# A change to a kernel

A Trainium2 kernel in Tile for eight cores. Each change is traced through the code before it is run; then its result is given, and at the end why.

## The inputs

From the reference program:

~~~python
D_MODEL = 2048
BATCH = 1
SEQ = 256
DEPTH = 1
CHUNK = 64
N_BRANCH = 4
BRANCH_WIDTH = D_MODEL // 2
POOL_WIDTH = BRANCH_WIDTH
POOL_WINDOWS = (2, 4, 8, 16)
POOL_GROUP = POOL_WIDTH // len(POOL_WINDOWS)
SSD_INNER = BRANCH_WIDTH
SSD_HEADDIM = 64
SSD_HEADS = SSD_INNER // SSD_HEADDIM
SSD_STATE = 128
SSD_GROUPS = 4
SSD_HPG = SSD_HEADS // SSD_GROUPS
SSD_CONV = 4
SSD_CONV_DIM = SSD_INNER + 2 * SSD_GROUPS * SSD_STATE
SSD_NORM_GROUPS = SSD_GROUPS
HGRN_KDIM = 128
HGRN_HEADS = BRANCH_WIDTH // HGRN_KDIM
HGRN_VDIM = BRANCH_WIDTH // HGRN_HEADS
HGRN_KEY_WIDTH = HGRN_HEADS * HGRN_KDIM
HGRN_VAL_WIDTH = HGRN_HEADS * HGRN_VDIM
MEM_TOKENS = 256
MEM_HEADS = 4
MEM_WIDTH = BRANCH_WIDTH
MEM_HEAD_DIM = MEM_WIDTH // MEM_HEADS
IN_SPLITS = (POOL_WIDTH, SSD_INNER, SSD_CONV_DIM, SSD_HEADS,
             HGRN_KEY_WIDTH, HGRN_KEY_WIDTH, HGRN_VAL_WIDTH, HGRN_VAL_WIDTH,
             MEM_WIDTH, N_BRANCH * D_MODEL)
IN_COLS = sum(IN_SPLITS)
N_EXPERTS = 64
~~~

The reference program's inputs, by name, type and shape, before any split over the cores:

~~~text
x: bfloat16 [1, 256, 2048]
mem: bfloat16 [1, 256, 2048]
w_in: bfloat16 [1, 2048, 17424]
conv_w: bfloat16 [1, 4, 2048]
conv_b: bfloat16 [1, 2048]
dt_bias: bfloat16 [1, 16]
a_log: bfloat16 [1, 16]
d_skip: bfloat16 [1, 16]
ssd_norm: bfloat16 [1, 1024]
pool_w: bfloat16 [1, 4, 256, 256]
pool_scale: bfloat16 [1, 1024]
hgrn_lb: bfloat16 [1, 1024]
hgrn_norm: bfloat16 [1, 128]
w_mem_kv: bfloat16 [1, 2048, 2048]
w_branch: bfloat16 [1, 4, 1024, 2048]
w_o: bfloat16 [1, 2048, 2048]
ln1_g: bfloat16 [1, 2048]
ln1_b: bfloat16 [1, 2048]
w_router: bfloat16 [1, 2048, 64]
router_bias: bfloat16 [1, 64]
w_exp_gate: bfloat16 [1, 64, 2048, 256]
w_exp_up: bfloat16 [1, 64, 2048, 256]
w_exp_down: bfloat16 [1, 64, 256, 2048]
w_sh_gate: bfloat16 [1, 2048, 256]
w_sh_up: bfloat16 [1, 2048, 256]
w_sh_down: bfloat16 [1, 256, 2048]
ln2_g: bfloat16 [1, 2048]
ln2_b: bfloat16 [1, 2048]
~~~

## The kernel

This version passes the check below. Parts that the changes do not touch are left out, as marked.

~~~python
import numpy as np
import concourse.bass as bass
from concourse import mybir
F32 = mybir.dt.float32
F16 = mybir.dt.float16
BF = mybir.dt.bfloat16
U8 = mybir.dt.uint8
ACT = mybir.ActivationFunctionType
ALU = mybir.AluOpType
AX = mybir.AxisListType
GROUPS = [list(range(8))]
CORES = ("core_a", "core_b", "hbm")
ALPHA = 2.0 ** 0.25
EPS = 1e-5
LEVELS = (128, 64, 32, 16, 8, 4)
CAP = 64
INFLIGHT = 2
def input_shard_spec():
    return {
        "w_branch": (None, None, None, CORES),
        "w_o": (None, CORES, None),
        "w_exp_gate": (None, CORES, None, None),
        "w_exp_up": (None, CORES, None, None),
        "w_exp_down": (None, CORES, None, None),
        "w_sh_gate": (None, None, CORES),
        "w_sh_up": (None, None, CORES),
        "w_sh_down": (None, CORES, None),
    }
def _bf16(a):
    import ml_dtypes
    return a.astype(ml_dtypes.bfloat16)
def _consts(nc):
    c = {}
    eye = np.eye(128, dtype=np.float32)
    c["idb"] = nc.inline_tensor(_bf16(eye), name="c_idb")
    c["idh"] = nc.inline_tensor(eye.astype(np.float16), name="c_idh")
    s = np.arange(128)[:, None]
    t = np.arange(128)[None, :]
    masks = []
    for m in LEVELS[1:]:
        same = (s // (2 * m)) == (t // (2 * m))
        masks.append(same & ((s // m) % 2 == 0) & ((t // m) % 2 == 1))
    masks.append(((s // 4) == (t // 4)) & (s <= t))
    mk = np.stack(masks, 1).astype(np.uint8)
# ... lines 45 to 52 left out
    st[:, 1, :] = 1.0
    c["strict"] = nc.inline_tensor(_bf16(st), name="c_strict")
    A = np.zeros((4, 128, 2, 256), np.float32)
    for gi, w in enumerate((2, 4, 8, 16)):
        M = np.zeros((256, 256), np.float32)
        for l in range(256):
            lo = max(l + 1 - w, 0)
            M[lo:l + 1, l] = 1.0 / (l + 1 - lo)
            M[l, l] -= 1.0
        A[gi] = M.reshape(2, 128, 256).transpose(1, 0, 2)
    c["poolA"] = nc.inline_tensor(A.astype(np.float16), name="c_poolA")
    io = np.broadcast_to(np.arange(CAP, dtype=np.float32)[None, :], (128, CAP)).copy()
    c["iota"] = nc.inline_tensor(io, name="c_iota")
    return c
def kernel(tc, ins, outs):
    nc = tc.nc
    C = _consts(nc)
    pid = nc.partition_id()
    V, S, G, T = nc.vector, nc.scalar, nc.gpsimd, nc.tensor
    out = outs[0][0]
    with tc.manual_schedule(engines={mybir.EngineType.PE}), tc.sbuf_pool(name="cst", bufs=1) as cp, tc.sbuf_pool(name="wts", bufs=12) as wp, \
            tc.sbuf_pool(name="act", bufs=1) as ap, \
            tc.psum_pool(name="pb", bufs=6) as pb, tc.psum_pool(name="pbig", bufs=2) as pbig:
        def bank(dt=F32, cols=512):
            return pb.tile([128, cols], dt, name="bank")
        def wslot():
            return wp.tile([128, 4160], BF, name="w")
        S.preload_act_table_set("natural_log_exp_and_others")
        big = []
        def after(a, b, sync=True):
            tc.add_manual_dep(a.ins, b.ins.name,
                              mybir.DependencyInfo(mybir.DependencyClass.Sync if sync else mybir.DependencyClass.NoSync,
                                                   mybir.DependencyReason.DATA), reason="order")
        def bigload(out_, in_):
            ins_ = nc.sync.dma_start(out=out_, in_=in_)
            if len(big) >= INFLIGHT:
                after(ins_, big[-INFLIGHT])
            big.append(ins_)
            return ins_
        def load3(src, a, tag=None):
            w = wslot() if tag is None else ap.tile([128, 4096], BF, name="wx", tag=tag)
            v = w[:, 0:4096].rearrange("p (a c) -> p a c", a=a)
            bigload(v, src)
            return v
        zb = cp.tile([128, 128], BF, name="zb")
        V.memset(zb[:], 0.0)
        ZR = zb[:].unsqueeze(1).broadcast_to([128, 4, 128])
        def warm(n):
            jk = pbig.tile([128, 512], F32, name="py")
            for i in range(n):
                T.matmul(jk[:], zb[:], ZR, start=True, stop=True)
        idb = cp.tile([128, 128], BF, name="idb")
        nc.scalar.dma_start(out=idb[:], in_=C["idb"][:])
        x_sb = wslot()[:, 0:4096].rearrange("p (t d) -> p t d", t=2)
        xr = ins["x"][0].rearrange("(t p) d -> p t d", p=128)
        for h in range(2):
            bigload(x_sb[:, :, h * 1024:(h + 1) * 1024], xr[:, :, h * 1024:(h + 1) * 1024])
        w_in = ins["w_in"][0]
        wir = w_in.rearrange("(k p) c -> p k c", p=128)
        col0 = pid * 1024 + (pid // 4) * 16
        wA = []
        for i in range(4):
            w = wslot()
            wv = w[:].rearrange("p (k c) -> p k c", k=4)
            if i == 0:
                for hk in range(2):
                    bigload(wv[:, 2 * hk:2 * hk + 2], wir[:, 2 * hk:2 * hk + 2, bass.ds(col0, 1040)])
            else:
                bigload(wv, wir[:, i * 4:(i + 1) * 4, bass.ds(col0, 1040)])
            wA.append(wv)
        m_sb = wslot()[:, 0:4096].rearrange("p (t d) -> p t d", t=2)
        bigload(m_sb, ins["mem"][0].rearrange("(t p) d -> p t d", p=128))
        head = pid // 2
        wkr = ins["w_mem_kv"][0].rearrange("(k p) c -> p k c", p=128)
        w_k = load3(wkr[:, :, bass.ds(head * 256, 256)], 16)
        n_wv = len(big)
        w_v = load3(wkr[:, :, bass.ds(head * 256 + 1024, 256)], 16)
        w_q = load3(wir[:, :, bass.ds(head * 256 + 8208, 256)], 16)
        n_g0 = len(big)
        w_g = [load3(wir[:, :, bass.ds(pid * 256 + 9232 + n * 2048, 256)], 16) for n in range(4)]
        wr = cp.tile([128, 16, 64], BF, name="wr")
        bigload(wr[:], ins["w_router"][0].rearrange("(k p) c -> p k c", p=128))
        pws = wslot()
        pwt = pws[:, 0:2048].rearrange("p (g j c) -> p g j c", g=4, j=2)
        bigload(pwt.rearrange("p g j c -> p (g j) c"), ins["pool_w"][0].rearrange("g (j p) c -> p (g j) c", p=128))
        wshg = pws[:, 2048:3072].rearrange("p (w k c) -> p w k c", w=2, k=16)
        bigload(wshg[:, 0], ins["w_sh_gate"][0].rearrange("(p k) c -> p k c", p=128))
        bigload(wshg[:, 1], ins["w_sh_up"][0].rearrange("(p k) c -> p k c", p=128))
        wsh = cp.tile([128, 2, 16, 32], BF, name="wsh")
        wbr = ins["w_branch"][0].rearrange("n (k p) c -> p (n k) c", p=128)
        n_wb = len(big)
        w_b = [None, load3(wbr[:, 16:32, :], 16)]
        w_b[0] = load3(wbr[:, 0:16, :], 16)
        w_o = load3(ins["w_o"][0].rearrange("(k p) c -> p k c", p=128), 2)
        def cload(name, shape, dt, src):
            t = cp.tile(shape, dt, name=name)
            G.dma_start(out=t[:], in_=src)
            return t
        prm = cp.tile([96, 128], BF, name="prm")
# ... lines 152 to 158 left out
        cwr = ins["conv_w"][0]
        G.dma_start(out=prm[80:84, :], in_=cwr[:, bass.ds(pid * 128, 128)])
        G.dma_start(out=prm[84:88, :], in_=cwr[:, bass.ds(pid * 128 + 1024, 128)])
        G.dma_start(out=prm[88:89, :], in_=ins["conv_b"][:, bass.ds(pid * 128, 128)])
        G.dma_start(out=prm[89:90, :], in_=ins["conv_b"][:, bass.ds(pid * 128 + 1024, 128)])
        G.dma_start(out=prm[90:91, :], in_=ins["hgrn_norm"][:, :])
        idh = cload("idh", [128, 128], F16, C["idh"][:])
        f32c = cload("f32c", [128, 3, 128], F32, C["f32c"][:])
        U32, ONE32, NEG = f32c[:, 0, :], f32c[:, 1, :], f32c[:, 2, :]
        masks = cload("masks", [128, 6, 128], U8, C["masks"][:])
        strict = cload("strict", [128, 2, 128], BF, C["strict"][:])
        poolA = cload("poolA", [128, 2, 256], F16, C["poolA"][bass.ds(head, 1)].rearrange("o p t c -> p (o t) c"))
        iota = cload("iota", [128, CAP], F32, C["iota"][:])
        hp = cp.tile([128, 3, 2], BF, name="hp")
        G.dma_start(out=hp[:, 0, :], in_=ins["dt_bias"][0, bass.ds(pid * 2, 2)].partition_broadcast(128))
        G.dma_start(out=hp[:, 1, :], in_=ins["a_log"][0, bass.ds(pid * 2, 2)].partition_broadcast(128))
        dsk = cp.tile([128, 1], BF, name="dsk")
        for h in range(2):
            G.dma_start(out=dsk[h * 64:(h + 1) * 64, :],
                        in_=ins["d_skip"][0, bass.ds(pid * 2 + h, 1)].partition_broadcast(64))
        rb = cp.tile([32, 64], BF, name="rb")
        G.dma_start(out=rb[:], in_=ins["router_bias"][0, :].partition_broadcast(32))
        eps = cp.tile([128, 1], F32, name="eps")
        V.memset(eps[:], EPS)
        one = cp.tile([128, 1], F32, name="one")
        V.memset(one[:], 1.0)
        xT = ap.tile([128, 16, 256], BF, name="xT", tag="B0")
        mT = ap.tile([128, 16, 256], BF, name="mT", tag="B1")
        def sigm(dst, src):
            S.activation(dst, src, ACT.Exp, scale=-1.0)
            S.activation(dst, dst, ACT.Ln, bias=one[0:dst.shape[0], 0:1])
            S.activation(dst, dst, ACT.Exp, scale=-1.0)
        def transpose_in(src, dst, nb=4):
            for q in range(4):
                ps = bank(BF, 1024)
                pv = ps[:].rearrange("p (k t) -> p k t", k=4)
                for k in range(4):
                    for t in range(2):
                        T.transpose(pv[:, k, t * 128:(t + 1) * 128], src[:, t, (q * 4 + k) * 128:(q * 4 + k + 1) * 128], idb[:])
                if q % 2 == 0:
                    V.tensor_copy(dst[:, q * 4:q * 4 + 4, :], pv)
                else:
                    S.copy(dst[:, q * 4:q * 4 + 4, :], pv)
        accs = [bank() for _ in range(4)]
        dtpt = pbig.tile([128, 512], F32, name="py")
        dtp = dtpt[:]
        for b in [x_[:] for x_ in accs] + [dtp]:
            T.matmul(b, zb[:], ZR, start=True, stop=False, skip_group_check=True)
        transpose_in(x_sb, xT, 1)
        a_src = ap.tile([128, 8, 264], F16, name="a_src", tag="AS")
        a_rx = ap.tile([128, 8, 264], F16, name="a_rx", tag="AR")
        for i in range(4):
            if i == 3:
                prp = pbig.tile([128, 1024], BF, name="py")
                T.transpose(prp[:, 0:96], prm[:], idb[0:96, 0:96])
                par = cp.tile([128, 96], F32, name="par")
                V.tensor_copy(par[:], prp[:, 0:96])
                PSC, L1G, L1B, L2G, L2B, SSN = par[:, 0:8], par[:, 8:24], par[:, 24:40], par[:, 40:56], par[:, 56:72], par[:, 72:80]
                CWX, CWB, CBX, CBB, HGN = par[:, 80:84], par[:, 84:88], par[:, 88:89], par[:, 89:90], par[:, 90:91]
                ncb = cp.tile([128, 2], F32, name="ncb")
                V.tensor_scalar(ncb[:], par[:, 88:90], -1.0, None, ALU.mult)
                dg = ap.tile([128, 2, 4, 128], BF, name="dg", tag="h1")
                for j in (4, 5, 6, 7, 0, 1, 2, 3):
                    V.tensor_scalar(dg[:, j // 4, j % 4, :], idb[:], par[:, 80 + j:81 + j], None, ALU.mult)
            for k in range(4):
                kt = i * 4 + k
                last = kt == 15
                for ct in range(8):
                    T.matmul(accs[ct // 2][:, (ct % 2) * 256:(ct % 2) * 256 + 256], wA[i][:, k, ct * 128:(ct + 1) * 128],
                             xT[:, kt, :], start=False, stop=last, skip_group_check=True)
                for t in range(2):
                    T.matmul(dtp[:, t * 16:(t + 1) * 16], xT[:, kt, t * 128:(t + 1) * 128], wA[i][:, k, 1024:1040],
                             start=False, stop=last, skip_group_check=True)
        for b in range(4):
            o = a_src[:, 2 * b:2 * b + 2, 0:256]
            i_ = accs[b][:].rearrange("p (s c) -> p s c", s=2)
            if b % 2 == 0:
                V.tensor_copy(o, i_)
            else:
                S.copy(o, i_)
        a_done = V.tensor_copy(a_src[:, :, 256:264].bitcast(F32).rearrange("p s (t h) -> p s t h", t=2),
                      dtp[:, 0:32].rearrange("p (t s h) -> p s t h", t=2, h=2))
        with tc.collective(replica_groups=GROUPS, shared_outs=[a_rx[:]], sems=1) as cc:
            n = cc.remote_dma_broadcast_einops(a_rx[:].bitcast(F32), a_src[:].bitcast(F32), remote_sem=cc.sems[0], rearrange="R p S f -> S p R f")
            cc.wait_inc(cc.sems[0], n, acquire=[a_rx[:]])
        after(big[n_wv], a_done)
        U_, Z_, XS_, BC_, Q_, F_, I_, GG_ = [a_rx[:, r, 0:256] for r in range(8)]
        dtr = a_rx[:, 3, 256:264].bitcast(F32).rearrange("p (t h) -> p t h", t=2)
        y03 = ap.tile([128, 2, 256], F16, name="y03")
        y12 = ap.tile([128, 2, 256], F16, name="y12")
        transpose_in(m_sb, mT)
        hpf = ap.tile([128, 2, 2], F32, name="hpf")
        V.tensor_copy(hpf[:], hp[:, 0:2, :])
        S.activation(hpf[:, 1, :], hpf[:, 1, :], ACT.Exp)
        dskf = ap.tile([128, 1], F32, name="dskf")
        V.tensor_copy(dskf[:], dsk[:])
        xh = ap.tile([128, 16, 128], BF, name="xh", tag="HW")
        V.tensor_copy(xh[:], xT[:, :, bass.ds((V.partition_id() % 2) * 128, 128)])
        kT = ap.tile([128, 2, 256], F16, name="kT", tag="KT")
        vm = ap.tile([128, 2, 256], F16, name="vm", tag="VM")
        qT = ap.tile([128, 2, 128], F16, name="qT", tag="qT")
        ps = bank()
        for c in range(2):
            for k in range(16):
                T.matmul(ps[:, c * 256:(c + 1) * 256], w_k[:, k, c * 128:(c + 1) * 128], mT[:, k, :], start=k == 0, stop=k == 15)
        S.copy(kT[:].rearrange("p c m -> p (c m)"), ps[:])
        cvb = []
        for j, src in ((1, BC_), (0, XS_)):
            ps = bank()
            for sh in range(4):
                T.matmul(ps[:, sh:256], dg[:, j, 3 - sh, :], src[:, 0:256 - sh], start=sh == 0, stop=sh == 3, skip_group_check=True)
            cvb.append(ps)
        cs = ap.tile([128, 2, 256], F32, name="cs", tag="EM")
        bch = ap.tile([128, 256], F16, name="bch", tag="bch")
        xsh = ap.tile([128, 256], F16, name="xsh")
        def conv_silu(j, dst):
            S.activation(cs[:, j, :], cvb[j][:, 0:256], ACT.Exp, scale=-1.0, bias=ncb[:, 1 - j:2 - j])
            S.activation(cs[:, j, :], cs[:, j, :], ACT.Ln, bias=one[:, 0:1])
            S.activation(cs[:, j, :], cs[:, j, :], ACT.Exp, scale=-1.0)
            return V.scalar_tensor_tensor(dst, cvb[j][:, 0:256], par[:, 89 - j:90 - j], cs[:, j, :], ALU.add, ALU.mult)
        bc_done = conv_silu(0, bch[:])
        after(big[n_g0 + 1], bc_done)
        bca = ap.tile([128, 8, 256], F16, name="bca", tag="BCA")
# ... lines 282 to 284 left out
        lf = ap.tile([128, 256], F32, name="lf", tag="LF")
        S.activation(lf[:], F_, ACT.Exp, scale=-1.0)
        S.activation(lf[:], lf[:], ACT.Ln, bias=one[:, 0:1])
        kf = ap.tile([128, 256], F32, name="kf", tag="kf")
        S.activation(kf[:], lf[:], ACT.Exp, scale=-1.0)
        bb = ap.tile([128, 256], F32, name="bb")
        V.tensor_tensor_scan(bb[:], one[:, 0:1].broadcast_to([128, 256]), lf[:], 0.0, ALU.mult, ALU.add)
        dt_ = ap.tile([128, 2, 2], F32, name="dt_")
        t1 = ap.tile([128, 2, 2], F32, name="t1")
        t2 = ap.tile([128, 2, 2], F32, name="t2")
# ... lines 295 to 300 left out
        ad = ap.tile([128, 2, 2], F32, name="ad")
        V.scalar_tensor_tensor(ad[:], dt_[:], -1.0, hpf[:, 1:2, :].broadcast_to([128, 2, 2]), ALU.mult, ALU.mult)
        adb = ap.tile([128, 2, 2, 128], F32, name="adb", tag="ADB")
        G.tensor_copy(adb[:].rearrange("p t h c -> p (t h) c"),
                      ad[:].rearrange("p t h -> p (t h)").unsqueeze(2).broadcast_to([128, 4, 128]))
        sg = ap.tile([128, 3, 256], F32, name="sg", tag="SG")
# ... lines 307 to 310 left out
        qf = ap.tile([128, 256], F32, name="qf", tag="qf")
        G.tensor_tensor(qf[:], Q_, sg[:, 1, :], ALU.mult)
        ee = ap.tile([128, 6, 256], F32, name="ee", tag="B4")
# ... lines 314 to 323 left out
        b4 = ap.tile([128, 256], F32, name="b4", tag="b4t")
        b4v = bb[:].rearrange("p (n m) -> p n m", m=4)
        V.tensor_tensor(b4[:].rearrange("p (n m) -> p n m", m=4), b4v, b4v[:, :, 0:1].broadcast_to([128, 64, 4]), ALU.subtract)
        e4 = ap.tile([128, 2, 256], F32, name="e4", tag="E4")
# ... lines 328 to 330 left out
        zs = ap.tile([128, 256], F32, name="zs", tag="zs")
        G.tensor_tensor(zs[:], Z_, sg[:, 0, :], ALU.mult)
        gs = ap.tile([128, 256], F32, name="gs", tag="gs")
        G.tensor_tensor(gs[:], GG_, sg[:, 2, :], ALU.mult)
        ps = bank(F16, 1024)
# ... lines 336 to 338 left out
        uv = ap.tile([128, 4, 128], F16, name="uv")
        V.tensor_copy(uv[:].rearrange("p c m -> p (c m)"), ps[:, 0:512])
        ps = bank()
# ... lines 342 to 345 left out
        ps = bank()
# ... lines 347 to 353 left out
        nacs = ap.tile([128, 2, 2], F32, name="nacs")
# ... lines 355 to 364 left out
        em = ap.tile([128, 2, 3, 128], F32, name="em", tag="EM")
# ... lines 366 to 371 left out
        xd = ap.tile([128, 2, 128], F16, name="xd")
# ... lines 373 to 376 left out
        ps = bank()
# ... lines 378 to 381 left out
        qk = ap.tile([128, 6, 256], F16, name="qk", tag="QK")
        for j, m in enumerate(LEVELS):
            def hv(a, s):
                return a.rearrange("p (n s m) -> p n s m", s=2, m=m)[:, :, s, :]
# ... lines 386 to 389 left out
        att = ap.tile([128, 3, 128], F16, name="att")
        G.memset(att[:], 0.0)
        gl = ap.tile([128, 8, 256], F16, name="gl", tag="B5")
        def gate_mm(n, d, ps):
            for k in range(16):
                T.matmul(ps[:, d * 256:(d + 1) * 256], w_g[n][:, k, d * 128:(d + 1) * 128], xT[:, k, :], start=k == 0, stop=k == 15)
        def gate_act(n, ps):
            gtmp = ap.tile([128, 512], F32, name="gtmp", tag="HW")
            S.activation(gtmp[:], ps[:], ACT.Exp, scale=-1.0)
            S.activation(gtmp[:], gtmp[:], ACT.Ln, bias=one[:, 0:1])
            S.activation(gl[:, 2 * n:2 * n + 2, :].rearrange("p d t -> p (d t)"), gtmp[:], ACT.Exp, scale=-1.0)
        gp0 = bank()
        gate_mm(0, 0, gp0)
        ps = bank()
        for c in range(2):
            T.matmul(ps[:, 0:256], qT[:, c, :], kT[:, c, :], start=c == 0, stop=c == 1)
        mx = ap.tile([128, 4], F32, name="mx")
        V.tensor_reduce(mx[:, 0:1], ps[:, 0:256], AX.X, ALU.max)
        V.tensor_scalar(mx[:, 1:2], mx[:, 0:1], -1.0 / 16.0, None, ALU.mult)
        pr = ap.tile([128, 256], F32, name="pr", tag="PRR")
        S.activation(pr[:], ps[:, 0:256], ACT.Exp, bias=mx[:, 1:2], scale=1.0 / 16.0, accum_out=mx[:, 2:3])
        V.reciprocal(mx[:, 3:4], mx[:, 2:3])
        prh = ap.tile([128, 256], F16, name="prh", tag="qT")
# ... lines 413 to 415 left out
        bT = ap.tile([128, 256], F16, name="bT")
        cT = ap.tile([128, 256], F16, name="cT")
# ... lines 418 to 423 left out
        mm = ap.tile([128, 2, 384], F16, name="mm", tag="PWX")
        for h in range(2):
            V.tensor_tensor(mm[:, h, :], em[:, h, :, :].rearrange("p b c -> p (b c)"), psg[:, 0:384], ALU.mult)
        def att_level(j):
            ph = bank()
            for t in range(2):
                cols = slice(t * 128, (t + 1) * 128)
                if j < 6:
                    T.matmul(ph[:, cols], qk[:, j, cols], qk[:, j, cols], start=True, stop=True)
                else:
                    T.matmul(ph[:, cols], e4[:, 1, cols], e4[:, 0, cols], start=True, stop=True)
            V.copy_predicated(att[:, 0:3:2, :], masks[:, j - 1:j, :].broadcast_to([128, 2, 128]),
                              ph[:, 0:256].rearrange("p (t c) -> p t c", t=2))
        ps = bank(F16, 1024)
        for c in range(2):
            T.transpose(ps[:, c * 128:(c + 1) * 128], prh[:, c * 128:(c + 1) * 128], idh[:])
        pT = ap.tile([128, 2, 128], F16, name="pT")
# ... lines 441 to 445 left out
        ps = bank()
# ... lines 447 to 450 left out
        ya = ap.tile([128, 8, 2, 256], F16, name="ya", tag="B2")
        yb = ap.tile([128, 8, 2, 256], F16, name="yb", tag="B3")
        def gather(dst, src):
            with tc.collective(replica_groups=GROUPS, shared_outs=[dst[:]], sems=1) as cc:
                n = cc.remote_dma_broadcast_einops(dst[:].rearrange("p r n t -> p r (n t)"), src[:].rearrange("p n t -> p (n t)"),
                                                   remote_sem=cc.sems[0], repeat="R p f -> S p R f")
                cc.wait_inc(cc.sems[0], n, acquire=[dst[:]])
# ... lines 458 to 460 left out
        for h, py in ((0, psy), (1, psy2)):
# ... lines 462 to 469 left out
        ysd = ap.tile([128, 256], F32, name="ysd", tag="xo")
        for h, py in ((0, psy), (1, psy2)):
# ... lines 472 to 478 left out
        osq = ap.tile([128, 256], F32, name="osq", tag="LF")
        S.activation(osq[:], po[:, 0:256], ACT.Square)
        V.tensor_tensor(y12[:, 0, :], ysd[:], zs[:], ALU.mult)
        og = ap.tile([128, 256], F32, name="og", tag="PRR")
# ... lines 483 to 487 left out
        rs = ap.tile([128, 256], F32, name="rs", tag="b4t")
# ... lines 489 to 499 left out
        xo = ap.tile([128, 16, 2, 16], BF, name="xo", tag="xo")
# ... lines 501 to 503 left out
        yp = ap.tile([128, 8, 256], F16, name="yp", tag="BCA")
# ... lines 505 to 512 left out
        mg = ap.tile([128, 2, 256], F32, name="mg", tag="ADB")
        mgh = ap.tile([128, 2, 256], F16, name="mgh", tag="KT")
        def yk(n, k):
            if n == 0:
                return yp[:, k, :]
            if n == 1:
                return yf[:, k, :]
            if n == 2:
                return yb[:, k, 1, :]
            h, c = k // 2, k % 2
            return ya[:, 2 * h:2 * h + 2, 1, c * 128:(c + 1) * 128]
        def branch(n, step):
# ... lines 525 to 532 left out
            else:
                tmp = ap.tile([128, 2, 256], F32, name="tmp", tag="E4")
                for d in range(2):
                    V.tensor_tensor(tmp[:, d], pv[:, d], gl[:, 2 * n + d, :], ALU.mult)
                    V.tensor_tensor((mgh if step == 3 else mg)[:, d], mg[:, d], tmp[:, d], ALU.add)
        branch(3, 0)
        yf = ap.tile([128, 8, 256], F16, name="yf", tag="SG")
        fac = ap.tile([128, 4, 256], F32, name="fac", tag="AS")
        sq32 = ap.tile([128, 8, 256], BF, name="sq32", tag="AR")
# ... lines 542 to 544 left out
        for g in range(0, 4, 2):
            ps = bank()
            for gg in range(2):
                for j in range(2):
                    T.matmul(ps[:, gg * 256:(gg + 1) * 256], strict[:, 1, :], sq32[:, 2 * (g + gg) + j, :], start=j == 0, stop=j == 1)
            fv = fac[:, g:g + 2, :].rearrange("p g t -> p (g t)")
            S.activation(fv, ps[:], ACT.Ln, scale=1.0 / 256.0, bias=eps[:, 0:1])
            S.activation(fv, fv, ACT.Exp, scale=-0.5)
            for r in range(2 * g, 2 * g + 4):
                if r % 4 == 3:
                    S.activation(yf[:, r, :], yb[:, r, 0, :], ACT.Copy, scale=SSN[:, r:r + 1])
                    G.tensor_tensor(yf[:, r, :], yf[:, r, :], fac[:, r // 2, :], ALU.mult)
                else:
                    V.scalar_tensor_tensor(yf[:, r, :], yb[:, r, 0, :], SSN[:, r:r + 1], fac[:, r // 2, :], ALU.mult, ALU.mult)
        branch(0, 2)
        branch(1, 3)
        part = ap.tile([128, 2, 8, 8, 32], F16, name="part", tag="B1")
        prx = ap.tile([128, 2, 8, 256], F16, name="prx", tag="B2")
        def evac_part(ps, d2, engine_v, part):
            for dd in range(2):
                o = part[:, d2 // 4, :, (d2 % 4) * 2 + dd, :].rearrange("p s (j q) -> p j s q", j=2)
                i_ = ps[:, dd * 256:(dd + 1) * 256].rearrange("p (j s q) -> p j s q", j=2, s=8)
                if engine_v:
                    h = V.tensor_copy(o, i_)
                else:
                    h = S.copy(o, i_)
            return h
        for d2 in range(8):
            ps = bank()
            for dd in range(2):
                dt0 = (d2 * 2 + dd) * 128
                for k in range(2):
                    T.matmul(ps[:, dd * 256:(dd + 1) * 256], w_o[:, k, dt0:dt0 + 128], mgh[:, k, :], start=k == 0, stop=k == 1)
            wo_done = evac_part(ps, d2, d2 % 2 == 0, part)
        warm(14)
        with tc.collective(replica_groups=GROUPS, shared_outs=[prx[:]], sems=2) as cc:
            ns = [cc.remote_dma_broadcast_einops(prx[:, q], part[:, q].rearrange("p s d t -> p s (d t)"), remote_sem=cc.sems[q],
                                                 rearrange="R p S f -> S p R f") for q in range(2)]
            for q in range(2):
                cc.wait_inc(cc.sems[q], ns[q], acquire=[prx[:, q]])
        def layer_norm(pre, dst, gg, bb_, half_done=None):
            pvt = pre[:].rearrange("p (d t) -> p t d", d=16)
            sq = ap.tile([128, 512], F32, name="lnsq", tag="E4")
            st = ap.tile([128, 64], F32, name="lnst")
            S.activation(sq[:], pre[:], ACT.Square)
            V.tensor_reduce(st[:, 0:32], pvt, AX.X, ALU.add)
            V.tensor_reduce(st[:, 32:64], sq[:].rearrange("p (d t) -> p t d", d=16), AX.X, ALU.add)
            warm(5)
            pl = bank()
            T.matmul(pl[:, 0:64], ONE32, st[:], start=True, stop=True)
            mu = ap.tile([128, 64], F32, name="lnmu")
            V.tensor_scalar(mu[:], pl[:, 0:64], 1.0 / 2048.0, None, ALU.mult)
            m2 = ap.tile([128, 32], F32, name="lnm2")
            V.tensor_tensor(m2[:], mu[:, 0:32], mu[:, 0:32], ALU.mult)
            V.tensor_tensor(mu[:, 32:64], mu[:, 32:64], m2[:], ALU.subtract)
            V.tensor_scalar(mu[:, 32:64], mu[:, 32:64], 0.0, None, ALU.max)
            S.activation(mu[:, 32:64], mu[:, 32:64], ACT.Ln, bias=eps[:, 0:1])
            S.activation(mu[:, 32:64], mu[:, 32:64], ACT.Exp, scale=-0.5)
            p3 = pre[:].rearrange("p (d t) -> p d t", d=16)
            mub = mu[:, 0:32].unsqueeze(1)
            rsb = mu[:, 32:64].unsqueeze(1)
            for hf in range(2):
                for eng, a, b in ((V, 0, 6), (G, 6, 8)):
                    r = slice(hf * 8 + a, hf * 8 + b)
                    sh = [128, b - a, 32]
                    pp = p3[:, r, :]
                    eng.tensor_tensor(pp, pp, mub.broadcast_to(sh), ALU.subtract)
                    eng.tensor_tensor(pp, pp, rsb.broadcast_to(sh), ALU.mult)
                    eng.tensor_tensor(pp, pp, gg[:, r].unsqueeze(2).broadcast_to(sh), ALU.mult)
                    eng.tensor_tensor(dst[:, r, :], pp, bb_[:, r].unsqueeze(2).broadcast_to(sh), ALU.add)
                if half_done is not None:
                    half_done(hf)
        def sum_parts(rxs):
            ps = bank()
            for q in range(2):
                n = 0
                for rx in rxs:
                    for r in range(8):
                        T.matmul(ps[:, q * 256:(q + 1) * 256], idh[:], rx[:, q, r, :], start=n == 0, stop=n == 8 * len(rxs) - 1)
                        n += 1
            return ps
        ps = sum_parts([prx])
        pre = ap.tile([128, 512], F32, name="pre", tag="ADB")
        V.scalar_tensor_tensor(pre[:], xo[:].rearrange("p d j q -> p (d j q)"), ALPHA, ps[:], ALU.mult, ALU.add)
        h1 = ap.tile([128, 16, 32], F32, name="h1", tag="h1")
        hh = ap.tile([128, 16, 32], BF, name="hh", tag="kf")
        hl = ap.tile([128, 16, 32], BF, name="hl", tag="qf")
        hw = ap.tile([32, 2048], BF, name="hw", tag="HW")
        ww = ap.tile([32, 64], F32, name="ww")
# ... lines 634 to 636 left out
        def ln1_half(q):
            r = slice(q * 8, q * 8 + 8)
            S.copy(hh[:, r, :], h1[:, r, :])
            ps = bank(BF, 1024)
            for k in range(8):
                T.transpose(ps[0:32, k * 128:(k + 1) * 128], hh[:, q * 8 + k, :], idb[:])
            for k in range(8):
                T.matmul(rps[0:32, 0:64], hh[:, q * 8 + k, :], wr[:, q * 8 + k, :], start=(q == 0 and k == 0), stop=False)
            S.copy(hw[:, q * 1024:q * 1024 + 512], ps[0:32, 0:512])
            hw_done.append(V.tensor_copy(hw[:, q * 1024 + 512:q * 1024 + 1024], ps[0:32, 512:1024]))
            V.tensor_tensor(hl[:, r, :], h1[:, r, :], hh[:, r, :], ALU.subtract)
            for k in range(8):
                T.matmul(rps[0:32, 0:64], hl[:, q * 8 + k, :], wr[:, q * 8 + k, :], start=False, stop=(q == 1 and k == 7))
        layer_norm(pre, h1[:], L1G, L1B, ln1_half)
        H = ap.tile([128, 2, 2048], BF, name="H", tag="B0")
        with tc.collective(replica_groups=GROUPS, shared_outs=[H[:]], sems=1) as cc:
            n = cc.remote_dma_broadcast_einops(H[:], hw[:], remote_sem=cc.sems[0], repeat="R (j p) c -> S (R p) j c",
                                               sizes={"j": 2})
            cc.wait_inc(cc.sems[0], n, acquire=[H[:]])
        sc = ap.tile([32, 64], F32, name="sc")
        sigm(sc[:], rps[0:32, 0:64])
        ch = ap.tile([32, 64], F32, name="ch")
        V.tensor_tensor(ch[:], sc[:], rb[:], ALU.add)
        g8 = ap.tile([32, 8, 8], F32, name="g8")
        for g in range(8):
            V.max(g8[:, g, :], ch[:, g * 8:(g + 1) * 8])
        gsc = ap.tile([32, 8], F32, name="gsc")
        V.tensor_tensor(gsc[:], g8[:, :, 0], g8[:, :, 1], ALU.add)
        gtop = ap.tile([32, 8], F32, name="gtop")
        V.max(gtop[:], gsc[:])
        gm = ap.tile([32, 8], U8, name="gm")
        cm = ap.tile([32, 8, 8], F32, name="cm")
        V.memset(cm[:], -1e4)
        V.tensor_scalar(gm[:], gsc[:], gtop[:, 3:4], None, ALU.is_ge)
        V.copy_predicated(cm[:], gm[:].unsqueeze(2).broadcast_to([32, 8, 8]), ch[:].rearrange("p (g e) -> p g e", g=8))
        etop = ap.tile([32, 8], F32, name="etop")
        V.max(etop[:], cm[:].rearrange("p g e -> p (g e)"))
        wt = ap.tile([32, 64], F32, name="wt")
        wsum = ap.tile([32, 2], F32, name="wsum")
        V.scalar_tensor_tensor(wt[:], cm[:].rearrange("p g e -> p (g e)"), etop[:, 7:8], sc[:], ALU.is_ge, ALU.mult)
        V.tensor_reduce(wsum[:, 0:1], wt[:], AX.X, ALU.add)
        V.reciprocal(wsum[:, 1:2], wsum[:, 0:1])
        ww_done = V.tensor_scalar(ww[:], wt[:], wsum[:, 1:2], 2.5, ALU.mult, ALU.mult)
        W = ap.tile([128, 2, 64], F32, name="W")
        with tc.collective(replica_groups=GROUPS, shared_outs=[W[:]], sems=1) as cc:
            n = cc.remote_dma_broadcast_einops(W[:], ww[:], remote_sem=cc.sems[0], repeat="R (j p) c -> S (R p) j c",
                                               sizes={"j": 2})
            cc.wait_inc(cc.sems[0], n, acquire=[W[:]])
        def glu(ps, nw, dst):
            sgt = ap.tile([128, 2 * nw], F32, name="glus%d" % nw, tag="E4")
            sigm(sgt[:], ps[:, 0:2 * nw])
            V.tensor_tensor(sgt[:], sgt[:], ps[:, 0:2 * nw], ALU.mult)
            V.tensor_tensor(dst, sgt[:], ps[:, 2 * nw:4 * nw], ALU.mult)
        hT = ap.tile([128, 16, 256], BF, name="hT", tag="B2")
        for q in range(4):
            ps = bank(BF, 1024)
            pv = ps[:].rearrange("p (k t) -> p k t", k=4)
            for k in range(4):
                for j in range(2):
                    T.transpose(pv[:, k, j * 128:(j + 1) * 128], H[:, j, q * 4 + k:2048:16], idb[:])
            if q % 2 == 0:
                S.copy(hT[:, q * 4:q * 4 + 4, :], pv)
            else:
                V.tensor_copy(hT[:, q * 4:q * 4 + 4, :], pv)
        warm(6)
        wm = ap.tile([128, 2, 8], F32, name="wm")
        V.tensor_copy(wm[:], W[:, :, bass.ds(vp * 8, 8)])
        sel = ap.tile([128, 2, 8], BF, name="sel")
        V.tensor_scalar(sel[:], wm[:], 0.0, None, ALU.is_gt)
        ps = bank()
        T.matmul(ps[:, 0:8], strict[:, 0, :], sel[:, 0, :], start=True, stop=True)
        T.matmul(ps[:, 8:16], strict[:, 1, :], sel[:, 0, :], start=True, stop=False)
        T.matmul(ps[:, 8:16], strict[:, 0, :], sel[:, 1, :], start=False, stop=True)
        pos = ap.tile([128, 16], F32, name="pos")
        V.tensor_scalar(pos[:], sel[:].rearrange("p j e -> p (j e)"), 1.0, -1e4, ALU.subtract, ALU.mult)
        V.tensor_tensor(pos[:], pos[:], ps[:, 0:16], ALU.add)
        Gt = ap.tile([128, 2, 8, CAP], BF, name="Gt", tag="EM")
        Gw = ap.tile([128, 2, 8, CAP], BF, name="Gw", tag="QK")
        posv = pos[:].rearrange("p (j e) -> p j e", j=2)
        for q in range(4):
            V.tensor_tensor(Gt[:, :, 2 * q:2 * q + 2, :], iota[:].unsqueeze(1).unsqueeze(1).broadcast_to([128, 2, 2, CAP]),
                            posv[:, :, 2 * q:2 * q + 2].unsqueeze(3).broadcast_to([128, 2, 2, CAP]), ALU.is_equal)
        G.tensor_tensor(Gw[:], Gt[:], wm[:].unsqueeze(3).broadcast_to([128, 2, 8, CAP]), ALU.mult)
        ysb2 = [ap.tile([128, 2, 2048], BF, name="ysb%d" % i, tag="B%d" % (3 + i)) for i in range(2)]
        weg, weu, wed = ins["w_exp_gate"][0], ins["w_exp_up"][0], ins["w_exp_down"][0]
        xgs, wes, acts = {}, {}, {}
        n_e = len(big)
        for q in range(4):
            for i in range(2):
                e = 2 * q + i
                wes[e] = (load3(weg[e].rearrange("(k p) c -> p k c", p=128), 16, "B1" if e == 4 else None),
                          load3(weu[e].rearrange("(k p) c -> p k c", p=128), 16, "B4" if e == 4 else None),
                          load3(wed[e].rearrange("(k p) c -> p k c", p=128), 2))
        after(big[n_wb + 1], y12_done)
        after(big[n_e + 6], wo_done)
        after(big[n_e + 9], ww_done)
        def gather_tok(q):
            xg = ap.tile([128, 16, 128], BF, name="xg%d" % (q % 2), tag=("AS", "AR")[q % 2])
            for half in range(4):
                ps = bank()
                for k in range(4):
                    kt = half * 4 + k
                    for j in range(2):
                        T.matmul(ps[:, k * 128:(k + 1) * 128], H[:, j, kt * 128:(kt + 1) * 128],
                                 Gt[:, j, 2 * q:2 * q + 2, :], start=j == 0, stop=j == 1)
                o = xg[:, half * 4:half * 4 + 4, :].rearrange("p k c -> p (k c)")
                if half % 2 == 0:
                    V.tensor_copy(o, ps[:])
                else:
                    S.copy(o, ps[:])
            xgs[q] = xg
        def gate_up(e):
            ps = bank()
            for wi in range(2):
                for f in range(2):
                    o = ps[:, (wi * 2 + f) * CAP:(wi * 2 + f + 1) * CAP]
                    for k in range(16):
                        T.matmul(o, wes[e][wi][:, k, f * 128:(f + 1) * 128], xgs[e // 2][:, k, (e % 2) * CAP:(e % 2 + 1) * CAP],
                                 start=k == 0, stop=k == 15)
            a = ap.tile([128, 2, CAP], BF, name="aex%d" % (e % 3))
            glu(ps, CAP, a[:].rearrange("p f t -> p (f t)"))
            acts[e] = a
        def down(q):
            for c in range(4):
                py = pbig.tile([128, 512], F32, name="py")
                for f in range(2):
                    for i in range(2):
                        T.matmul(py[i * CAP:(i + 1) * CAP, :], acts[2 * q + i][:, f, :],
                                 wes[2 * q + i][2][:, f, c * 512:(c + 1) * 512], start=f == 0, stop=f == 1)
                o = ysb2[q // 2][:, q % 2, c * 512:(c + 1) * 512]
                if c % 2 == 0:
                    V.tensor_copy(o, py[:])
                else:
                    S.copy(o, py[:])
        gather_tok(0)
        gate_up(0)
# ... lines 773 to 778 left out
        wsd = ap.tile([128, 512], BF, name="wsd", tag="gs")
        for j in range(4):
            G.dma_start(out=wsd[32 * j:32 * j + 32, :], in_=ins["w_sh_down"][0][:, j * 512:(j + 1) * 512])
        psh, psu = bank(), bank()
        for w, ps in enumerate((psh, psu)):
            for k in range(16):
                T.matmul(ps[0:32, 0:256], wsh[:, w, k, :], hT[:, k, :], start=k == 0, stop=k == 15)
        sgs = ap.tile([32, 256], F32, name="sgs", tag="zs")
        sigm(sgs[:], psh[0:32, 0:256])
        V.tensor_tensor(sgs[:], sgs[:], psh[0:32, 0:256], ALU.mult)
        ash = ap.tile([128, 4, 256], BF, name="ash", tag="ADB")
        G.memset(ash[:], 0.0)
        for j in range(4):
            r = slice(32 * j, 32 * j + 32)
            V.tensor_tensor(ash[r, j, :], sgs[:], psu[0:32, 0:256], ALU.mult)
        gate_up(4)
        down(1)
        gather_tok(3)
        gate_up(5)
        down(2)
        GwT = ap.tile([128, 4, 256], BF, name="GwT", tag="PWX")
        ps = bank(BF, 1024)
        for q in range(4):
            for j in range(2):
                T.transpose(ps[:, q * 256 + j * 128:q * 256 + (j + 1) * 128],
                            Gw[:, j, 2 * q:2 * q + 2, :].rearrange("p e c -> p (e c)"), idb[:])
        S.copy(GwT[:].rearrange("p q t -> p (q t)"), ps[:])
        def combine(qs, dst, with_shared):
            for d2 in range(8):
                ps = bank()
                for dd in range(2):
                    dt0 = (d2 * 2 + dd) * 128
                    o = ps[:, dd * 256:(dd + 1) * 256]
                    for n_, q in enumerate(qs):
                        T.matmul(o, ysb2[q // 2][:, q % 2, dt0:dt0 + 128], GwT[:, q, :], start=n_ == 0,
                                 stop=n_ == len(qs) - 1 and not with_shared)
                    if with_shared:
                        T.matmul(o, wsd[:, dt0 % 512:dt0 % 512 + 128], ash[:, dt0 // 512, :], start=False, stop=True)
                evac_part(ps, d2, d2 % 2 == 0, dst)
        early = ap.tile([128, 2, 8, 8, 32], F16, name="early", tag="B0")
        prxe = ap.tile([128, 2, 8, 256], F16, name="prxe", tag="B1")
        prx2 = ap.tile([128, 2, 8, 256], F16, name="prx2", tag="B2")
        combine((0, 1, 2), early, True)
        with tc.collective(replica_groups=GROUPS, shared_outs=[prxe[:]], sems=2) as cc:
            ns = [cc.remote_dma_broadcast_einops(prxe[:, q], early[:, q].rearrange("p s d t -> p s (d t)"), remote_sem=cc.sems[q],
                                                 rearrange="R p S f -> S p R f") for q in range(2)]
            for q in range(2):
                cc.wait_inc(cc.sems[q], ns[q], acquire=[prxe[:, q]])
        gate_up(6)
        gate_up(7)
        down(3)
        part2 = ap.tile([128, 2, 8, 8, 32], F16, name="part2", tag="B0")
        combine((3,), part2, False)
        warm(14)
        with tc.collective(replica_groups=GROUPS, shared_outs=[prx2[:]], sems=2) as cc:
            ns = [cc.remote_dma_broadcast_einops(prx2[:, q], part2[:, q].rearrange("p s d t -> p s (d t)"), remote_sem=cc.sems[q],
                                                 rearrange="R p S f -> S p R f") for q in range(2)]
            for q in range(2):
                cc.wait_inc(cc.sems[q], ns[q], acquire=[prx2[:, q]])
        ps = sum_parts([prxe, prx2])
        pre2 = ap.tile([128, 512], F32, name="pre2", tag="EM")
        V.scalar_tensor_tensor(pre2[:], h1[:].rearrange("p d t -> p (d t)"), ALPHA, ps[:], ALU.mult, ALU.add)
        ob = ap.tile([128, 16, 32], BF, name="ob", tag="VM")
        fo = ap.tile([32, 2, 1024], BF, name="fo", tag="HW")
        fin = ap.tile([128, 2, 2, 1024], BF, name="fin", tag="B3")
        ov = out.rearrange("(j q) (h c) -> q h j c", j=2, h=2)
        warm(8)
        def ln2_half(q):
            ps = bank(BF, 1024)
            for k in range(8):
                T.transpose(ps[0:32, k * 128:(k + 1) * 128], ob[:, q * 8 + k, :], idb[:])
            S.copy(fo[:, q, 0:512], ps[0:32, 0:512])
            V.tensor_copy(fo[:, q, 512:1024], ps[0:32, 512:1024])
        layer_norm(pre2, ob[:], L2G, L2B, ln2_half)
        with tc.collective(replica_groups=GROUPS, shared_outs=[fin[:]], sems=2) as cc:
            ns = [cc.remote_dma_broadcast_einops(fin[:, q], fo[:, q], remote_sem=cc.sems[q], repeat="R (j p) c -> S (R p) j c",
                                                 sizes={"j": 2}) for q in range(2)]
            for q in range(2):
                cc.wait_inc(cc.sems[q], ns[q], acquire=[fin[:, q]])
        for q in range(2):
            nc.sync.dma_start(out=ov[:, q], in_=fin[:, q])
~~~

## The check

Each version is built for the chip and then run in the instruction-level simulator with its race detector on. The run must end, and the outputs must be finite and agree with the reference within bounds. A version can fail by a data race, a semaphore race, a deadlock, NaN or inf, wrong values, a read of memory that it has not written, or a refusal by the build. The simulator fills memory that was never written with NaN and refuses most reads of bytes that still belong to an earlier tile. Tile gives a tile its slot at its first write; tiles of one tag take their slots in the order in which the code first writes them, while other ready work may be reordered; a deadlock over slots is found when the kernel is built. The race detector takes semaphore waits and drains, with what follows from them, as order. Queue order serves between TensorE's matmuls and transposes, except in the row-tile case below; on another engine it does not order a compute instruction's write after an earlier compute instruction's read, whatever the distance. It also counts as data races, when nothing orders them, two engines on one PSUM bank and 32-partition quadrant, reads included; two matmuls from different row tiles of one tiling mode into one bank and quadrant; and two Pool instructions in which different Q7 cores both read or both write the same 16 partitions, the cores being counted from each operand's start partition. A wait on an engine's compute instruction covers its earlier compute instructions. Most reads of SBUF or PSUM bytes last written under another tensor's name are refused, padding included.

## Change 1, to the kernel above

~~~diff
--- before.py
+++ after.py
@@ -4,6 +4,7 @@
 F32 = mybir.dt.float32
 F16 = mybir.dt.float16
 BF = mybir.dt.bfloat16
+I32 = mybir.dt.int32
 U8 = mybir.dt.uint8
 ACT = mybir.ActivationFunctionType
 ALU = mybir.AluOpType
@@ -14,6 +15,7 @@
 EPS = 1e-5
 LEVELS = (128, 64, 32, 16, 8, 4)
 CAP = 64
+BASE = 64
 INFLIGHT = 2
 def input_shard_spec():
     return {
@@ -89,10 +91,13 @@
                 after(ins_, big[-INFLIGHT])
             big.append(ins_)
             return ins_
-        def load3(src, a, tag=None):
+        def load3(src, a, tag=None, chain=True):
             w = wslot() if tag is None else ap.tile([128, 4096], BF, name="wx", tag=tag)
             v = w[:, 0:4096].rearrange("p (a c) -> p a c", a=a)
-            bigload(v, src)
+            if chain:
+                bigload(v, src)
+            else:
+                nc.sync.dma_start(out=v, in_=src)
             return v
         zb = cp.tile([128, 128], BF, name="zb")
         V.memset(zb[:], 0.0)
@@ -717,6 +722,13 @@
             V.tensor_tensor(Gt[:, :, 2 * q:2 * q + 2, :], iota[:].unsqueeze(1).unsqueeze(1).broadcast_to([128, 2, 2, CAP]),
                             posv[:, :, 2 * q:2 * q + 2].unsqueeze(3).broadcast_to([128, 2, 2, CAP]), ALU.is_equal)
         G.tensor_tensor(Gw[:], Gt[:], wm[:].unsqueeze(3).broadcast_to([128, 2, 8, CAP]), ALU.mult)
+        pcn = bank()
+        for j in range(2):
+            T.matmul(pcn[:, 0:8], strict[:, 1, :], sel[:, j, :], start=j == 0, stop=j == 1)
+        cnt = ap.tile([128, 2], F32, name="cnt")
+        cnti = ap.tile([128, 1], I32, name="cnti")
+        V.tensor_reduce(cnt[:, 0:1], pcn[:, 0:8], AX.X, ALU.max)
+        V.tensor_copy(cnti[:], cnt[:, 0:1])
         ysb2 = [ap.tile([128, 2, 2048], BF, name="ysb%d" % i, tag="B%d" % (3 + i)) for i in range(2)]
         weg, weu, wed = ins["w_exp_gate"][0], ins["w_exp_up"][0], ins["w_exp_down"][0]
         xgs, wes, acts = {}, {}, {}
@@ -819,6 +831,54 @@
         prxe = ap.tile([128, 2, 8, 256], F16, name="prxe", tag="B1")
         prx2 = ap.tile([128, 2, 8, 256], F16, name="prx2", tag="B2")
         combine((0, 1, 2), early, True)
+        rv = nc.values_load(cnti[0:1, 0:1], min_val=0, max_val=256,
+                            skip_runtime_bounds_check_because="a count of at most 256 tokens")
+        with tc.If(rv > BASE):
+            with tc.For_i(0, 8, 1) as e:
+                wgo = load3(weg[bass.ds(e, 1)].rearrange("o (k p) c -> p (o k) c", p=128), 16, chain=False)
+                wuo = load3(weu[bass.ds(e, 1)].rearrange("o (k p) c -> p (o k) c", p=128), 16, chain=False)
+                wdo = load3(wed[bass.ds(e, 1)].rearrange("o (k p) c -> p (o k) c", p=128), 2, chain=False)
+                for c in range((256 - BASE + CAP - 1) // CAP):
+                    po_ = ap.tile([128, 2, 2], F32, name="po_")
+                    V.tensor_scalar(po_[:, :, 0:1], posv[:, :, bass.ds(e, 1)], float(BASE + c * CAP), None, ALU.subtract)
+                    V.tensor_copy(po_[:, :, 1:2], wm[:, :, bass.ds(e, 1)])
+                    gto = ap.tile([128, 2, CAP], BF, name="gto", tag="bT")
+                    gwo = ap.tile([128, 2, CAP], BF, name="gwo", tag="cT")
+                    V.tensor_tensor(gto[:], iota[:].unsqueeze(1).broadcast_to([128, 2, CAP]),
+                                    po_[:, :, 0:1].broadcast_to([128, 2, CAP]), ALU.is_equal)
+                    V.tensor_tensor(gwo[:], gto[:], po_[:, :, 1:2].broadcast_to([128, 2, CAP]), ALU.mult)
+                    xgo = ap.tile([128, 16, CAP], BF, name="xgo", tag="AS")
+                    for h in range(2):
+                        ps = bank()
+                        for k in range(8):
+                            for j in range(2):
+                                T.matmul(ps[:, k * CAP:(k + 1) * CAP], H[:, j, (h * 8 + k) * 128:(h * 8 + k + 1) * 128], gto[:, j, :],
+                                         start=j == 0, stop=j == 1)
+                        V.tensor_copy(xgo[:, h * 8:h * 8 + 8, :].rearrange("p k c -> p (k c)"), ps[:])
+                    ps = bank()
+                    for wi, w in enumerate((wgo, wuo)):
+                        for f in range(2):
+                            for k in range(16):
+                                T.matmul(ps[:, (wi * 2 + f) * CAP:(wi * 2 + f + 1) * CAP], w[:, k, f * 128:(f + 1) * 128], xgo[:, k, :],
+                                         start=k == 0, stop=k == 15)
+                    aco = ap.tile([128, 2, CAP], BF, name="aco", tag="pT")
+                    glu(ps, CAP, aco[:].rearrange("p f t -> p (f t)"))
+                    yo = ap.tile([CAP, 2048], BF, name="yo", tag="SG")
+                    for q in range(4):
+                        ps = bank()
+                        for f in range(2):
+                            T.matmul(ps[0:CAP, :], aco[:, f, :], wdo[:, f, q * 512:(q + 1) * 512], start=f == 0, stop=f == 1)
+                        S.copy(yo[:, q * 512:(q + 1) * 512], ps[0:CAP, :])
+                    ps = bank(BF, 1024)
+                    for j in range(2):
+                        T.transpose(ps[0:CAP, j * 128:(j + 1) * 128], gwo[:, j, :], idb[:])
+                    gwt = ap.tile([CAP, 256], BF, name="gwt", tag="xd")
+                    V.tensor_copy(gwt[:], ps[0:CAP, 0:256])
+                    for dt0 in range(16):
+                        ps = bank()
+                        T.matmul(ps[:, 0:256], yo[:, dt0 * 128:(dt0 + 1) * 128], gwt[:], start=True, stop=True)
+                        o = early[:, dt0 // 8, :, dt0 % 8, :].rearrange("p s (j q) -> p j s q", j=2)
+                        V.tensor_tensor(o, o, ps[:, 0:256].rearrange("p (j s q) -> p j s q", j=2, s=8), ALU.add)
         with tc.collective(replica_groups=GROUPS, shared_outs=[prxe[:]], sems=2) as cc:
             ns = [cc.remote_dma_broadcast_einops(prxe[:, q], early[:, q].rearrange("p s d t -> p s (d t)"), remote_sem=cc.sems[q],
                                                  rearrange="R p S f -> S p R f") for q in range(2)]
~~~

### Trace

1. Hunks in order.
 - `I32` and `BASE = 64`: a dtype name and a constant.
 - `load3` gains `chain=True`; with `chain=False` the DMA is issued on the sync queue without an entry in `big`. Touches the `w` slots (12).
 - After `Gw`: `pcn` (one `pb` bank), two matmuls, and `cnt`, `cnti` (8 B and 4 B, new tags).
 - After `combine((0, 1, 2), early, True)`: `values_load`, `tc.If(rv > BASE)`, `tc.For_i(0, 8, 1)`, three `w` slots per trip, and a Python loop over `c`. Tags `po_`, `bT`, `cT`, `AS`, `pT`, `SG`, `xd` and `E4` (through `glu`), plus `pb` banks. It reads `H`, `posv`, `wm`, `iota` and `idb`, and reads and writes `early`.

2. `load3`. Does the default alter old calls? `chain=True` takes `bigload(v, src)` as before, so the indices `n_wv`, `n_g0`, `n_wb` and `n_e` into `big` are unchanged. Unchained loads come after every `after(big[...])` line. Closed.

3. `pcn`. `strict[:, 1, :]` is all ones by `st[:, 1, :] = 1.0`. For j=0 the matmul has start, for j=1 stop; both write columns 0..7 of one bank, contracting 128 tokens each. So each partition holds each local expert's full count over 256 tokens. `sel` is written by `V.tensor_scalar(sel[:], ...)` before. The bf16 inputs are 0 and 1, so the sums are exact. `V.tensor_reduce` reads all eight columns; one PSUM input on VectorE is legal. `V.tensor_copy(cnti[:], cnt[:, 0:1])` converts a small whole number to int32. `values_load` reads `cnti[0:1, 0:1]`, written under that name. Closed.

4. Is `pcn`'s bank a problem for slots? Six `pb` slots; the previous bank holds `ps[:, 0:16]`, read by the `pos` addition, which precedes. `pcn`'s only reader is the reduce, written before the next `bank()` in `gather_tok(0)`. It frees in order.

5. The body's index arithmetic. `range((256 - 64 + 64 - 1) // 64)` = 255 // 64 = 3, so c = 0, 1, 2 subtract 64, 128, 192 from positions. Positions are exclusive prefix counts, so 64..255 are covered; an unselected token has 1e4 added and matches no `iota` value. The first trip e=0 reads `posv[:, :, 0]`, a middle one e=4, the last e=7; `posv` has 8 columns. Weights `weg[bass.ds(e, 1)]` give [128, 16, 256], matching `load3`'s view of 4096 columns. Closed.

6. Sizes and previous holders of the reused tags.
 - `gto`, `gwo`: 2·64·2 = 256 B in `bT`/`cT` of 512 B.
 - `xgo`: 16·64·2 = 2048 B in `AS`, whose largest printed tile is `a_src` at 8·264·2 = 4224 B.
 - `yo`: 4096 B in `SG`, where `yf` is also 4096 B.
 - `aco`: 256 B in `pT` of 512 B.
 - `gwt`: 512 B in `xd` of 512 B.

 Do the former holders end before? The printed `AS` holder is `xg` for q=2, which `gate_up(4)` and `gate_up(5)` read, both before `combine`. `yf` is read by `branch(1, 3)`, long before. `bT`, `cT`, `pT` and `xd` belong to the scan stage; some of their readers are in left-out lines, none of which lies after line 778. Closed for these tags.

7. The `w` slots. Loads for experts 6 and 7 hold six of the 12 until `gate_up(6)`, `gate_up(7)` and `down(3)`, which come after the If. The loop needs three more. Experts 0 to 5 have their last uses in `down(0)`, `down(1)` and `down(2)`, of which the printed ones precede `combine`; enough slots are free.

8. PSUM in the body. Each `bank()` is read by one VectorE or ScalarE stage and replaced. `yo` evacuation writes `ps[0:CAP, :]`, 512 fp32 in one bank. The transpose output is BF from a BF input, as elsewhere. `V.tensor_tensor(o, o, ps...)` has one PSUM input. No conflict of engines on one bank appears that Tile's dependencies would leave open.

9. Now the operands read late. The body has `T.matmul(ps[:, k * CAP:(k + 1) * CAP], H[:, j, (h * 8 + k) * 128:(h * 8 + k + 1) * 128], gto[:, j, :], ...)`. Where does `H` live at that point? `H = ap.tile([128, 2, 2048], BF, name="H", tag="B0")`, 8192 B. And `early = ap.tile([128, 2, 8, 8, 32], F16, name="early", tag="B0")`, 2·8·8·32·2 = 8192 B. The pool is `tc.sbuf_pool(name="act", bufs=1)`, so tag `B0` has one slot, which `xT`, `H`, `early` and `part2` take in turn.

10. Before the change, `H`'s last printed reader is `gather_tok(3)`, which stands before `combine((0, 1, 2), early, True)`; `early` could then take the slot. With the change, `H` is read inside the If, after `combine`. Follow the dependencies:
 - `early` is first written by `evac_part(ps, 0, True, early)` in the first trip (d2=0) of `combine`. That write needs the `B0` slot.
 - The slot comes free when `H` is released, and the release depends on all of `H`'s accessors, among them the body's matmuls.
 - Those matmuls stand on PE after `combine`'s matmuls, and PE's order is as written (`manual_schedule(engines={mybir.EngineType.PE})`).
 - `combine` needs eight banks, d2 = 0..7, from six in `pb`. None can be evacuated into `early`, so the seventh `bank()` has no slot and PE stops before the If.
 - Independently, the body's `V.tensor_tensor(o, o, ps...)` reads `early`, so within the If unit `early` must already be written.

11. Could the If escape this because its condition may be false at run time? Slots are assigned when the kernel is built, where the body is traced in any case and its reads of `H` count as accesses. The If is scheduled as a discrete unit, so the body's reads of `H` cannot be moved ahead of `combine` apart from its `early` accesses. The cycle stands for any token counts.

12. Could `H` be something else by then? No printed line rebinds `H`, and the diff leaves both tags alone. Lines 773 to 778 are left out and lie before `early`; they cannot shorten a lifetime that the body extends.

13. Other late reads, briefly. `posv` (of `pos`), `wm`, `iota` and `idb` have tags of their own. `prxe` is first written by the collective after the If, and `prx2` by the later one.

14. Weighing. The arithmetic, sizes and PSUM use hold. What remains is certain on every schedule: `early` needs the only `B0` slot from `H`, while `H` is still wanted by a body that runs after `early` has been written. The forecast is a deadlock over slots, found when the kernel is built, before any value or race could be judged.

Verdict before the run: it deadlocks (chance of passing: 3 in 100).

### Result

The version deadlocked.

~~~text
concourse.bass_interp.DeadlockException: Deadlock detected!
Tile early_2224 (needed by I-2236, InstTensorCopy from kernel.py::573) is waiting for a slot of tag 'B0' of pool 'act' (bufs=1); all of that tag's slots are held by H_1330.
Tile bank_2293 (needed by I-2294, InstMatmult from kernel.py::825) is waiting for a slot of tag 'bank' (without tag= or offset=, a tile's tag is its name) of pool 'pb' (bufs=6); all of that tag's slots are held by bank_2227, bank_2238, bank_2249, bank_2260, bank_2271, bank_2282.
If the tiles on a line above must be live at the same time, raise bufs= for their tag or give some of them another tag.
Core 0, ins I-2237, InstTensorCopy from kernel.py::573 deadlocked waiting for instruction I-2236, InstTensorCopy from kernel.py::573 to start in instruction I-2237
Core 0, ins I-2248, InstTensorCopy from kernel.py::575 deadlocked waiting for instruction I-2247, InstTensorCopy from kernel.py::575 to start in instruction I-2248
Core 0, ins I-2259, InstTensorCopy from kernel.py::573 deadlocked waiting for instruction I-2258, InstTensorCopy from kernel.py::573 to start in instruction I-2259
Core 0, ins I-2270, InstTensorCopy from kernel.py::575 deadlocked waiting for instruction I-2269, InstTensorCopy from kernel.py::575 to start in instruction I-2270
Core 0, ins I-2295, InstMatmult from kernel.py::825 deadlocked waiting for instruction I-2294, InstMatmult from kernel.py::825 to start in instruction I-2295
Core 0, ins I-2296, InstMatmult from kernel.py::825 deadlocked waiting for instruction I-2295, InstMatmult from kernel.py::825 to start in instruction I-2296
Core 0, ins I-2297, InstMatmult from kernel.py::828 deadlocked waiting for instruction I-2296, InstMatmult from kernel.py::825 to start in instruction I-2297
Core 0, ins I-2298, InstMatmult from kernel.py::825 deadlocked waiting for instruction I-229
~~~

## Trying a fix

Steps 9 and 10 found this fault: `early_2224` waits in I-2236 for tag `B0` (bufs=1), held by `H_1330`, and `bank_2293` is the seventh `bank`. A repair can give `early` another slot; `B2`, equal in size, has lost `hT` by then.

~~~diff
--- before.py
+++ after.py
@@ -828,5 +828,5 @@
                         T.matmul(o, wsd[:, dt0 % 512:dt0 % 512 + 128], ash[:, dt0 // 512, :], start=False, stop=True)
                 evac_part(ps, d2, d2 % 2 == 0, dst)
-        early = ap.tile([128, 2, 8, 8, 32], F16, name="early", tag="B0")
+        early = ap.tile([128, 2, 8, 8, 32], F16, name="early", tag="B2")
         prxe = ap.tile([128, 2, 8, 256], F16, name="prxe", tag="B1")
         prx2 = ap.tile([128, 2, 8, 256], F16, name="prx2", tag="B2")
~~~

`hT`, `early` and `prx2` take `B2` in turn: the shared-expert matmuls read `hT` before `combine`, and `prx2` is first written after the sends of `early`. `H` keeps `B0` through the If, and `part2` follows it. All are 8192 B, so no space is added. The new risk is that peers' writes to `prx2` must wait for this core's sends of `early`. A fault in the dynamic body, never reached before, weighs more. Chance of passing: 75 in 100.

The patched version passed the check.

The run confirms that all slots, the `w` slots for the loop's three loads included, can be assigned with `early` on `B2`, and that the checked values and order hold; the patched version was not run on a chip. The patch cures the fault and keeps the whole change. It moves a wait: `prx2` cannot take peers' writes until the sends of `early` are done, while `part2` now waits for the last reads of `H` instead of for those sends. The run does not show whether the If was entered.

## Why change 1 failed

The rule that decides the case is that a tile takes its slot at its first write, and that the previous holder must be finished by then; the section on the check states when the slot is given. In the kernel before change 1 the last printed reader of `H` is `gather_tok(3)`, before `combine`, and that protected the shared tag. Change 1 reads `H` again inside the If, which stands after the `combine` that has to write `early`. The build stops while the instructions are being ordered, so no program exists and nothing reaches a chip.

The trace in hindsight. Steps 9 and 10 decided it, and they hold. Step 8 is false where it says "Each `bank()` is read by one VectorE or ScalarE stage": the gate and up bank passed to `glu` is read by ScalarE once, in `sigm`, and by VectorE twice. Step 8 is also false in "`yo` evacuation writes `ps[0:CAP, :]`": the matmul writes that bank, and `S.copy` reads it into `yo`. Step 6 puts `pT` in the scan stage, but the printed lines allocate it right after the transposes of `prh`, in the softmax over `qT` and `kT`; its conclusion stands, since no line after 778 of the kernel before the change reads `pT`. Step 6 also names `xg` for q=2 as printed, while the call `gather_tok(2)` is likely in the left-out lines 773 to 778. Step 5's "exclusive prefix counts" rests on the left-out lines of `_consts`. Step 7's free `w` slots rest partly on left-out calls; the patched version's pass shows that the three loads find slots at build.

To carry over. When a block added after a tile's old last use reads or writes that tile, find the later tiles that need its slot (with `bufs=1`, the next tile of the tag), and check whether the new access can run only after such a tile's first write. Here the written order on PE and the body's own reads of `early` force that order.
